# A change to a kernel

A Trainium2 kernel in Tile. Each change is traced through the code before it is run; then its result is given, and at the end why.

## The inputs

From the reference program:

~~~python
D_MODEL = 2048
BATCH = 1
SEQ = 256
DEPTH = 1
MIX_WIDTH = D_MODEL
ATTN_WIDTH = MIX_WIDTH // 2
CONV_WIDTH = MIX_WIDTH - ATTN_WIDTH
HEAD_DIM = 128
N_HEADS = ATTN_WIDTH // HEAD_DIM
CONV_GROUP = 128
N_CONV_GROUPS = CONV_WIDTH // CONV_GROUP
CONV_K = 3
IN_WIDTH = 3 * ATTN_WIDTH + 3 * CONV_WIDTH
MOBA_BLOCK = 256
MOBA_TOPK = 3
Q_CHUNK = 32
D_FF = 5632
FFN_CONV_K = 3
EPS = 1e-6
NEG_INF = -1e30
kernel_name = "hybrid_moba_shortconv_convffn_block"
_drawn_inputs = setup_inputs
def setup_inputs(seed: int = 0) -> dict:
    key = jax.random.key(seed)
    ks = jax.random.split(key, 20)
    f32 = jnp.float32
    nrm = lambda k, shape, s: jax.random.normal(k, shape, f32) * s
    gain = lambda k, shape: 1.0 + 0.02 * jax.random.normal(k, shape, f32)
    return {
        "x": jax.random.normal(ks[0], (BATCH, SEQ, D_MODEL), f32),
        "c": jax.random.normal(ks[1], (BATCH, D_MODEL), f32),
        "w_ada": nrm(ks[2], (DEPTH, D_MODEL, 6 * D_MODEL), 0.5 * D_MODEL ** -0.5),
        "b_ada": nrm(ks[3], (DEPTH, 6 * D_MODEL), 0.02),
        "norm1_g": gain(ks[4], (DEPTH, D_MODEL)),
        "w_in": nrm(ks[5], (DEPTH, D_MODEL, IN_WIDTH), D_MODEL ** -0.5),
        "q_norm_g": gain(ks[6], (DEPTH, HEAD_DIM)),
        "k_norm_g": gain(ks[7], (DEPTH, HEAD_DIM)),
        "conv_w": nrm(ks[8], (DEPTH, CONV_K, CONV_WIDTH), CONV_K ** -0.5),
        "conv_b": nrm(ks[9], (DEPTH, CONV_WIDTH), 0.02),
        "attn_out_g": gain(ks[10], (DEPTH, ATTN_WIDTH)),
        "conv_out_g": gain(ks[11], (DEPTH, CONV_WIDTH)),
        "w_out": nrm(ks[12], (DEPTH, MIX_WIDTH, D_MODEL), MIX_WIDTH ** -0.5),
        "norm2_g": gain(ks[13], (DEPTH, D_MODEL)),
        "w_ffn_up": nrm(ks[14], (DEPTH, D_MODEL, 2 * D_FF), D_MODEL ** -0.5),
        "ffn_conv_w": nrm(ks[15], (DEPTH, FFN_CONV_K, 2 * D_FF), FFN_CONV_K ** -0.5),
        "ffn_conv_b": nrm(ks[16], (DEPTH, 2 * D_FF), 0.02),
        "w_ffn_down": nrm(ks[17], (DEPTH, D_FF, D_MODEL), D_FF ** -0.5),
    }
def setup_inputs(seed=0):
    import zlib
    import numpy as np
    out = dict(_drawn_inputs(seed))
    spreads = {}
    factors = {'norm1_g': 7.366,
     'q_norm_g': 8.0,
     'k_norm_g': 8.0,
     'conv_b': 8.0,
     'attn_out_g': 8.0,
     'conv_out_g': 8.0,
     'norm2_g': 8.0,
     'ffn_conv_b': 8.0}
    for name, (base, spread) in spreads.items():
        noise = np.random.default_rng([zlib.crc32(name.encode()), seed]).standard_normal(out[name].shape)
        drawn = base * np.exp(spread * noise) if base else spread * noise
        out[name] = __import__('jax').numpy.asarray(drawn.astype(out[name].dtype))
    for name, factor in factors.items():
        out[name] = (out[name] * factor).astype(out[name].dtype)
    return out
~~~

## The kernel

This version passes the check below. Parts that the changes do not touch are left out, as marked.

~~~python
from contextlib import ExitStack
import concourse.bass as bass
import concourse.tile as tile
from concourse import mybir
from concourse.masks import make_identity
from concourse._compat import with_exitstack
F32 = mybir.dt.float32
F32R = mybir.dt.float32r
AF = mybir.ActivationFunctionType
ALU = mybir.AluOpType
AX = mybir.AxisListType
P = 128
D = 2048
S = 256
NK = D // P
ATT = 1024
HD = 128
NH = 8
DFF = 5632
EPS = 1e-6
SCALE = HD ** -0.5
# ... lines 22 to 39 stand in the diff
         [1, 2, 256, True, 1, 2], [4, 8, 512, False, 64, 8], [3, 0, 1024, False, 46, 10]],
 'bufs': [42, 6, 6, 3, 3],
 'turns': [['c', 0, 2], ['v', 0, 2], ['g', 0, 2], ['x', 0, 2], ['q', 0, 2], ['q', 2, 4], ['c', 2, 4], ['k', 0, 4],
           ['g', 2, 4], ['x', 2, 4], ['x', 4, 8], ['v', 2, 4], ['g1', 4, 8], ['k1', 4, 8], ['v0', 4, 8], ['c', 4, 8],
           ['g0', 4, 8], ['v1', 4, 8], ['q1', 4, 8], ['q0', 4, 16], ['k0', 4, 8], ['k0', 8, 16], ['v0', 8, 16],
           ['q1', 8, 12], ['q1', 12, 16], ['k1', 8, 16], ['v1', 8, 16], ['c0', 8, 16], ['x0', 8, 16], ['g0', 8, 16],
           ['x1', 8, 16], ['c1', 8, 16], ['g1', 8, 16]],
 'fill': [[3, 12]],
 'fill_at': [0, 14, 11],
 'tr3': 0,
 'keep': {},
 'taps': [1, 2, 22],
 'sslag': 1,
 'split': 8,
 'heads': [2, 8, 8, 4, 5, 5, 4, 4],
 'head_steps': [1, 1, 2, 3, 5],
 'conv': [[1, 3, 3, 3, 5, 8, 8, 8], [1, 2, 3, 2, 2, 3, 5, 5]],
 'qk': [[3, 5], [3, 7]],
 'norms': [52, 55],
 'x1': 47,
 'fcols': 14,
 'vload': 17,
 'slag': [[1, 3], [4, 9]],
 'hold': [1, 1, 0],
 'evac': [1, 1, 1],
 'sq': [5, 8, 2],
# ... lines 66 to 72 stand in the diff
         'qk_norm': 0,
         'out_norm': 0,
         'cols': -1,
         'conv_q': 0,
         'att_q': -1,
         'up_gate': 2,
         'hold_a': 2,
         'spread': 1,
         'conv_m': 0,
         'ffn_cols': 0,
         'h_chunks': 1,
         'evac_a': 2,
         'evac_down': 0,
         'conv_p': 1,
         'up_conv': 2,
         'att_p': 0,
         'ss_part': 0,
         'up_sum': -1,
         'sq_out': -1,
         'att_s': -1,
         'tr_out': 1,
         'evac': 1,
         'qk_stat': 2,
         'load_x': 1,
         'att_t': 0,
         'att_o': 2,
         'gate_down': -1,
         'conv_g': 2,
         'conv_c': -1,
         'evac_in': 0,
         'qk_root': 0,
         'evac_out': -1,
         'bias': -1,
         'add_bias': -1,
         'up_silu': 2,
         'ss_cols': -1,
         'sum_rows': 1,
         'evac_sum': -1,
         'join_load': 1,
         'join_sum': 2},
 'up0': [[1, 2, 4], [0, 3, 4], [0, 2, 2], [0, 1, 3], [2, 2, 4], [2, 4, 6]],
 'la': 2,
 'near': 3,
# ... lines 116 to 122 stand in the diff
 'h_lag': 0,
# ... lines 124 to 133 stand in the diff
    tc: tile.TileContext,
    x, c, w_ada, b_ada, norm1_g, w_in, q_norm_g, k_norm_g, conv_w, conv_b,
    attn_out_g, conv_out_g, w_out, norm2_g, w_up, fcw, fcb, w_down, out,
):
    nc = tc.nc
    mm = nc.tensor.matmul
    act = nc.scalar.activation
    V = nc.vector
    const = ctx.enter_context(tc.tile_pool(name="const", bufs=1))
    sb = ctx.enter_context(tc.tile_pool(name="sb", bufs=1))
    ps = ctx.enter_context(tc.tile_pool(name="ps", bufs=1, space=bass.MemoryType.PSUM))
    ctx.enter_context(tc.manual_schedule())
    def bank(name):
        return ps.tile([P, 512], F32, tag="b", bufs=8, name=name)
    N_T2K, N_T1K, N_RAW, N_HL, N_T4K = CFG["bufs"]
    def t2k(name, dt=F32):
        return sb.tile([P, 512], dt, tag="t2k", bufs=N_T2K, name=name)
    def t1k(name, dt=F32):
        return sb.tile([P, 256], dt, tag="t1k", bufs=N_T1K, name=name)
    def small(n, name):
        return sb.tile([P, n], F32, tag="small", bufs=16, name=name, padded_shape=[P, 32])
    def t4k(name, dt=F32):
        return sb.tile([P, 1024], dt, tag="t4k", bufs=N_T4K, name=name)
    def rows(t, srcs, queue):
        at = 0
# ... lines 159 to 181 left out
    def to_cols(v, n, name):
# ... lines 183 to 185 left out
        act(t, p[:, :n], AF.Copy)
# ... lines 187 to 189 left out
        V.tensor_scalar(m, ss, scale, EPS, op0=ALU.mult, op1=ALU.add)
# ... lines 191 to 193 left out
        V.reciprocal(out=r, in_=t)
        V.scalar_tensor_tensor(out=t, in0=r, scalar=-0.5, in1=r, op0=ALU.mult, op1=ALU.mult)
        V.tensor_tensor(out=t, in0=t, in1=m, op=ALU.mult)
        V.scalar_tensor_tensor(out=r, in0=t, scalar=1.5, in1=r, op0=ALU.add, op1=ALU.mult)
# ... lines 198 to 202 left out
    def load_next():
        if not pending:
            return
        issue, key = pending.pop(0)
# ... lines 207 to 209 left out
        t = sb.tile([P, 4, 512], F32, tag="raw", bufs=N_RAW, name="raw")
        issue(t)
        ready.append((key, t))
    def take(key):
        n = [k for k, _ in ready].index(key)
        return ready.pop(n)[1]
# ... lines 216 to 230 left out
    held = []
    def weight_sums(n):
        t = take(("w", n))
        V.tensor_tensor(out=t[:, 1::2], in0=t[:, 1:3], in1=t[:, 3:4].to_broadcast([P, 2, 512]), op=ALU.add)
        V.tensor_tensor(out=t[:, 2], in0=t[:, 1], in1=t[:, 2], op=ALU.add)
        V.tensor_tensor(out=t[:, 0], in0=t[:, 0], in1=t[:, 2], op=ALU.add)
        held.append(t)
    def split_hi(i, gate=None):
        half = slots[i][1]
        t = held.pop(0) if half == "B" else take(("w", i))
        n = {"A": 3, "B": 4}.get(half, half)
        if gate is not None:
            w = t[:, :n]
            V.tensor_tensor(out=w, in0=w, in1=gB[gate].unsqueeze(1).to_broadcast([P, n, 512]), op=ALU.mult)
        hi = sb.tile([P, 4, 512], F32R, tag="hi", bufs=N_HL, name="hi")
        act(hi[:, :n], t[:, :n], AF.Copy)
        halfway.append((t, hi, n))
    def split_lo():
        t, hi, n = halfway.pop(0)
        lo = sb.tile([P, 4, 512], F32R, tag="lo", bufs=N_HL, name="lo")
        V.tensor_tensor(out=lo[:, :n], in0=t[:, :n], in1=hi[:, :n].bitcast(F32), op=ALU.subtract)
        splits.append((hi, lo))
        load_next()
    csil = const.tile([P, NK], F32, name="csil")
    crep = const.tile([P, NK, 32], F32, name="crep")
    A1 = const.tile([P, NK], F32, name="A1")
    B1 = const.tile([P, NK], F32, name="B1")
    A2 = const.tile([P, NK], F32, name="A2")
    B2 = const.tile([P, NK], F32, name="B2")
    class Ada:
        def __init__(self, part, c0, n, pe):
            self.part, self.c0, self.n, self.pe = part, c0, n, pe
            self.rows = 2048 // n
            self.tiles = NK // self.rows
# ... lines 265 to 274 left out
        def home(self):
            what = f"ada{self.part}_{self.c0}"
            self.acc = sb.tile([P, 4, 512], F32, tag="raw", bufs=N_RAW, name=what).rearrange("p a b -> p (a b)")
# ... lines 278 to 282 left out
        def consume(self, r):
            t = self.view(take((self, r)))
            if r == 0 and self.acc is None:
                what = f"ada{self.part}_{self.c0}"
                self.acc = (bank(what) if self.pe else t4k(what) if self.n > 512 else t2k(what))[:, :self.n]
            for j in range(self.rows):
# ... lines 289 to 294 left out
                elif i == 0 and self.n <= 1024:
# ... lines 296 to 300 left out
        def gate(self):
            return self.part in (G1, G2)
        def evac(self):
            if self.pe:
                ev = t2k(f"adae{self.part}_{self.c0}")[:, :self.n]
                act(ev, self.acc, AF.Copy)
                self.acc = ev
        def sum_rows(self):
# ... lines 309 to 313 left out
            r = t2k(f"adar{self.part}")
            act(r, p, AF.Copy)
# ... lines 316 to 323 left out
        def cols(self, bare=False):
            m = self.nch
            z = small(8, "adaz")[:, :m]
            for h in range(0, m, 4):
                n = min(4, m - h)
                p = bank(f"adac{self.part}_{self.c0}")
# ... lines 330 to 335 left out
                else:
                    for k in range(n):
                        act(self.acc[:, (h + k) * P:(h + k + 1) * P], p[:, k * P:(k + 1) * P], AF.Copy,
                            accum_out=z[:, h + k:h + k + 1])
            done.update((self.part, self.c0 + k) for k in range(m))
            b = bcol[:, self.part * NK + self.c0:self.part * NK + self.c0 + m]
# ... lines 342 to 346 left out
            else:
                A, g = (A1, g1n) if self.part == SC1 else (A2, gain["n2"])
                V.scalar_tensor_tensor(out=z, in0=z, scalar=1.0, in1=b, op0=ALU.add, op1=ALU.add)
                V.tensor_tensor(out=A[:, s], in0=z, in1=g[:, s], op=ALU.mult)
    gsum = nc.dram_tensor("gate_sums", (2, D), F32, kind="Internal").ap()
    gB = {}
    slots, tasks, extra = [], {}, {}
    def at(i, f, *a):
        tasks.setdefault(i, []).append((CFG["cls"].get(f.__name__, 0), f, a))
# ... lines 356 to 366 left out
    def mm_tok(key, hi, lo, kts, nk, first, last, by_t=False, halves=False):
        if first:
            mainp[key] = [bank(f"m{key}{t}") for t in range(3 if halves else 2)]
        parts = [(0, 0, slice(0, 512))]
        parts += [(1, 1, slice(0, 256)), (1, 2, slice(256, 512))] if halves else [(1, 1, slice(0, 512))]
        order = [(low, k, *p) for low in (False, True) for k in range(nk) for p in parts]
        if by_t:
            order = [e for p in parts for e in order if e[3] == p[1]]
        for low, k, t, i, s in order:
            o = mainp[key][i][:, :s.stop - s.start]
            a, b = (v[:, t * P:(t + 1) * P] for v in kts[k])
            if low:
                mm(o, a, lo[:, k, s], start=False, stop=(last and k == nk - 1))
# ... lines 380 to 382 left out
    def evac_in(f):
        if in_last.get(f) == now[0]:
            done.add(f)
        for t in range(2):
            p = mainp[f][t]
            if (f, t) not in pacc:
                pacc[f, t] = t2k(f"pa_{f}{t}")
                act(pacc[f, t], p, AF.Copy)
# ... lines 391 to 404 left out
    for f, ka, kb in CFG["turns"]:
        fs, step = ((f,), 4) if f in COL else ((f + "0", f + "1"), 2)
        for g in fs:
            assert upto.get(g, 0) == ka
            upto[g] = kb
        turns += [(fs, k) for k in range(ka, kb, step)]
    assert len(upto) == 12 and set(upto.values()) == {16}
    uses = {}
    for i, (fs, _) in enumerate(turns):
        for f in fs:
            uses.setdefault(f, []).append(i)
    for i, (fs, k) in enumerate(turns):
        def near(f, d):
            u = uses[f]
            n = u.index(i) + d
            return 0 <= n < len(u) and abs(u[n] - i) <= CFG["keep"].get(f, CFG["near"])
        def go(hi, lo, fs=fs, k=k, new=[not near(f, -1) for f in fs], end=[not near(f, 1) for f in fs]):
            m = 4 // len(fs)
            for h, f in enumerate(fs):
                mm_tok(f, hi[:, h::len(fs)], lo[:, h::len(fs)], [hT[k + j] for j in range(m)], m, new[h], end[h])
        def go_first(hi, lo, fs=fs, end=[not near(f, 1) for f in fs]):
            for f in fs:
                mainp[f] = [bank(f"m{f}{t}") for t in range(2)]
            for low in (False, True):
                for k in range(2):
                    for h, f in enumerate(fs):
                        for v in hT[k][:1 if low else 2]:
                            for t in range(2):
                                mm(mainp[f][t], v[:, t * P:(t + 1) * P], (lo if low else hi)[:, 2 * k + h],
                                   start=k == 0 and not low and v is hT[k][0], stop=low and k == 1 and end[0])
        slots.append((pair_load(k, fs[0]) if len(fs) == 2 else w_load(w_in, k, 4, [(COL[fs[0]] * 512, 512)]), 4,
                      go if i else go_first))
        for f in fs:
            if not near(f, 1):
                at(len(slots), evac_in, f)
            if i == uses[f][-1]:
                in_last[f] = len(slots)
    N_IN = len(slots)
# ... lines 443 to 446 left out
    def load_x():
        for t in range(2):
            for f in range(4):
                x1[t, f] = t2k(f"x1_{t}{f}")
                nc.sync.dma_start(x1[t, f], x[0, t * P:(t + 1) * P, f * 512:(f + 1) * 512])
    def evac_a(f):
        done.add("ea")
        for t in range(2):
            y = t2k(f"y{f}{t}")
            V.scalar_tensor_tensor(out=y, in0=mainp["A", f][t], scalar=rAC["A"][:, t:t + 1], in1=gB[G1, f],
# ... lines 457 to 459 left out
    def hold_a(f):
        assert ("A", f) in done
        for t in range(2):
            ya[t, f] = t2k(f"y{f}{t}")
            act(ya[t, f], mainp["A", f][t], AF.Copy, scale=rAC["A"][:, t:t + 1])
    def evac_out(f):
        assert ("C", f) in done
# ... lines 467 to 473 left out
    def sq_out(f):
        assert f"ev{f}" in done
        done.add(f"sq{f}")
        for t in range(2):
            act(t2k("x1s"), x1[t, f], AF.Square, accum_out=ss2[:, f, t:t + 1])
    def rows_of(t, f):
        return out[0, t * P:(t + 1) * P, f * 512:(f + 1) * 512]
    def spill(f):
        assert f"sq{f}" in done and f"tr{f}" in done
        for t in range(2):
            nc.scalar.dma_start(rows_of(t, f), x1.pop((t, f)))
    def unspill(f):
        for t in range(2):
            x1[t, f] = t2k(f"x1_{t}{f}")
            nc.sync.dma_start(x1[t, f], rows_of(t, f))
    def tr_out(f):
        assert f"ev{f}" in done
        done.add(f"tr{f}")
        for h in range(2):
# ... lines 493 to 497 left out
            x1T[f * 2 + h] = t2k(f"x1T{f}{h}")
            act(x1T[f * 2 + h], p, AF.Copy)
    def ss_part():
        assert {"sq0", "sq1", "sq2"} <= done
        done.add("part")
        V.tensor_reduce(out=ss2[:, 3], in_=ss2[:, :3].rearrange("p f t -> p t f"), axis=AX.X, op=ALU.add)
        V.tensor_scalar(ss2[:, 3], ss2[:, 3], 1.0 / D, EPS, op0=ALU.mult, op1=ALU.add)
        act(small(2, "pre"), ss2[:, 3], AF.Sqrt)
    seq = [(g, part, k) for part, k0 in (("A", 0), ("C", 8)) for k in (k0, k0 + 4) for g in (0, 1)]
    seq += [(g, part, k) for g in (2, 3) for part, k0 in (("A", 0), ("C", 8)) for k in (k0, k0 + 4)]
    for n, (f, part, k) in enumerate(seq):
        def go(hi, lo, part=part, f=f, k=k, tf=n == len(seq) - 1):
# ... lines 510 to 512 left out
        slots.append((w_load(w_out, k, 4, [(f * 512, 512)]), 4, go))
        i = len(slots)
        if f < 3 and k == 4:
            at(i + CFG["hold"][f], hold_a, f)
        elif f < 3 and k == 12:
# ... lines 518 to 520 left out
        elif f == 3 and k == 4:
            at(i, evac_a, f)
            at(i + CFG["part"], ss_part)
    N_OUT = len(slots)
    h2T, gT, zp = {}, {}, {}
    nrm = {}
    def evac_c(f):
        assert "ea" in done and "part" in done
# ... lines 529 to 531 left out
        y = [t2k(f"z{f}{t}") for t in range(2)]
        def one(t, s, i):
# ... lines 534 to 539 left out
            act(t2k("x1s")[:, s], x1[t, f][:, s], AF.Square, accum_out=q[:, i:i + 1])
# ... lines 541 to 557 left out
    def norm2():
        assert {"tr0", "tr1", "ev3"} <= done
# ... lines 560 to 567 left out
        ks = list(range(cut[0]))
        h2_chunks(ks[:2], p[:, :256])
        act(rB[0], p[:, :256], AF.Copy)
# ... lines 571 to 574 left out
    def h2_chunks(ks, rB):
        assert all((part, c) in done for part in (SC2, SH2) for c in ks)
# ... lines 577 to 579 left out
        for n in range(len(ks) + 1):
            if n < len(ks):
# ... lines 582 to 585 left out
                h2T[k] = t2k(f"h2_{k}", F32R)
                act(h2T[k][:, :256], t, AF.Identity, bias=B2[:, k:k + 1])
            if n:
                k = ks[n - 1]
                V.scalar_tensor_tensor(out=h2T[k][:, 256:], in0=ts[k], scalar=B2[:, k:k + 1],
                                       in1=h2T[k][:, :256].bitcast(F32), op0=ALU.add, op1=ALU.subtract)
        us = {}
        for n in range(len(wide) // 2 + 1):
            if n < len(wide) // 2:
                k = wide[2 * n]
                u = us[k] = t2k("h2f")
# ... lines 597 to 603 left out
                act(h[:, :, 0], pair(u), AF.Copy)
                us[k] = u, h
            if n:
                k = wide[2 * n - 2]
                u, h = us[k]
                V.tensor_tensor(out=h[:, :, 1], in0=pair(u), in1=h[:, :, 0].bitcast(F32), op=ALU.subtract)
# ... lines 610 to 618 left out
    def conv3(b, y, w, bias, i, taps):
# ... lines 620 to 622 left out
        for d in (1, 2):
# ... lines 624 to 628 left out
            else:
                z = t2k("tap")
                for j in range(2):
                    s = slice(j * 256, j * 256 + 256)
                    act(z[:, s], b[:, s], AF.Copy, scale=w[2 - d][:, i + j:i + j + 1])
                V.tensor_tensor(out=pair(y)[:, :, d:], in0=pair(z)[:, :, :256 - d], in1=pair(y)[:, :, d:], op=ALU.add)
    ub, uy = {}, {}
    def up_sum(grp, one):
        new = grp not in ub
        if one:
            if new:
                ub[grp] = [t2k(f"ub{grp}") for _ in range(2)]
            for ft in range(4):
                p, d = zp[grp][ft][:, :256], ub[grp][ft // 2][:, (ft % 2) * 256:(ft % 2) * 256 + 256]
                if new:
                    act(d, p, AF.Copy)
                else:
                    V.tensor_tensor(out=d, in0=p, in1=d, op=ALU.add)
            del zp[grp]
            return
        c = [t2k(f"ub{grp}") for _ in range(2)]
        for ft in range(4):
            act(c[ft // 2][:, (ft % 2) * 256:(ft % 2) * 256 + 256], zp[grp][ft][:, 256:], AF.Copy)
        for ft in range(4):
            d = c[ft // 2][:, (ft % 2) * 256:(ft % 2) * 256 + 256]
            V.tensor_tensor(out=d, in0=zp[grp][ft][:, :256], in1=d, op=ALU.add)
        if new:
            ub[grp] = c
        else:
            for a, b in zip(ub[grp], c):
                V.tensor_tensor(out=a, in0=a, in1=b, op=ALU.add)
        del zp[grp]
    def up_conv(grp):
        uy[grp] = [t2k(f"uy{grp}") for _ in range(2)]
        for w in range(2):
            conv3(ub[grp][w], uy[grp][w], fcols[:3], fcols[3], w * 44 + 2 * grp, CFG["taps"][1] if grp < CFG["taps"][2] else 0)
        del ub[grp]
# ... lines 666 to 700 stand in the diff
        return f >= CFG["fold"]
    def evac_down(f):
        assert f"gd{f}" in done
        for t in range(2):
            y = t2k(f"d{f}{t}")
            w = 256 if f == 3 and t == 1 else 512
            for h in range(0, 512, w):
                s = slice(h, h + w)
                p = mainp["D", f][t + h // 256]
                if fold(f):
                    V.tensor_tensor(out=y[:, s], in0=p[:, :w], in1=x1[t, f][:, s], op=ALU.add)
                else:
                    V.tensor_tensor(out=y[:, s], in0=p[:, :w], in1=gB[G2, f][:, s], op=ALU.mult)
                    V.tensor_tensor(out=y[:, s], in0=y[:, s], in1=x1[t, f][:, s], op=ALU.add)
                nc.sync.dma_start(rows_of(t, f)[:, s], y[:, s])
    def gate_down(f):
        done.add(f"gd{f}")
        for t in range(2):
            V.tensor_tensor(out=dacc[t, f], in0=dacc[t, f], in1=gB[G2, f], op=ALU.mult)
            V.tensor_tensor(out=x1[t, f], in0=dacc[t, f], in1=x1[t, f], op=ALU.add)
    scr = nc.dram_tensor("down_sums", (2, 8, P, 512), F32, kind="Internal").ap()
    begun, summed = set(), set()
    def evac_sum(seg, cp, j):
        p, y = mainp["U", seg, cp][j], t2k("pu")
        if j in CFG["unit_act"]:
            act(y, p, AF.Copy)
        else:
            V.tensor_copy(y, p)
        if (cp, j) in summed:
            nc.gpsimd.dma_start(scr[cp, j], y, accum_op=ALU.add)
        else:
            nc.gpsimd.dma_start(scr[cp, j], y)
        summed.add((cp, j))
    joined = {}
    def join_load(cp):
        joined[cp] = [t2k("ju") if (cp, j) in summed else None for j in range(8)]
        for j, y in enumerate(joined[cp]):
            if y is not None:
                nc.sync.dma_start(y, scr[cp, j])
    def join_sum(cp):
        p2, q3, p1, q4, q7, q6, q5, x22 = joined.pop(cp)
        sub, add = ALU.subtract, ALU.add
        if p1 is not None:
# ... lines 744 to 746 left out
            if x22 is None:
# ... lines 748 to 750 left out
        for t, n, y in ((0, 0, p2), (0, 1, q3), (1, 0, q4), (1, 1, x22)):
            dacc[t, 2 * cp + n] = y
    STD = {(0, 0): 0, (0, 1): 1, (1, 0): 3, (1, 1): 7}
    USE = {"s": (0, 1, 3, 7), "A": (0, 1, 2), "B": (3, 4, 5, 6)}
    def down_std(seg, cp, grp, ends):
        def go(hi, lo):
            for low in (False, True):
                for k in range(2):
                    for n in range(2):
                        for t in range(2):
                            j = STD[t, n]
                            key = seg, cp, j
                            a, b = (v[:, t * P:(t + 1) * P] for v in gT[2 * grp + k])
                            if low:
                                mm(bank_of(key), a, lo[:, 2 * k + n], start=False, stop=j in ends and k == 1)
                            else:
                                mm(bank_of(key), a, hi[:, 2 * k + n], start=key not in begun, stop=False)
                                begun.add(key)
                                mm(bank_of(key), b, hi[:, 2 * k + n], start=False, stop=False)
        return go
    def down_unit(seg, cp, grp, half, ends):
        def go(hi, lo):
            st = (gU if half == "B" else gA)[grp]
            for low in (False, True):
                for n, j in enumerate(USE[half]):
                    key, (a, b) = (seg, cp, j), st[n]
                    if low:
                        mm(bank_of(key), a, lo[:, n], start=False, stop=j in ends)
                    else:
                        mm(bank_of(key), a, hi[:, n], start=key not in begun, stop=False)
                        begun.add(key)
                        mm(bank_of(key), b, hi[:, n], start=False, stop=False)
        return go
    def bank_of(key):
        seg, cp, j = key
        m = mainp.setdefault(("U", seg, cp), {})
# ... lines 787 to 793 stand in the diff
                w = w_down[0, :, cp * 1024:(cp + 1) * 1024]
                nc.sync.dma_start(t[:, :2].rearrange("p a b -> p (a b)"), w[2 * grp * P:(2 * grp + 1) * P])
                nc.sync.dma_start(t[:, 2], w[(2 * grp + 1) * P:(2 * grp + 2) * P, :512])
                return
            nc.sync.dma_start(t.rearrange("p (k h) f -> p k (h f)", k=2),
                              w_down[0, 2 * grp * P:(2 * grp + 2) * P, cp * 1024:(cp + 1) * 1024]
                              .rearrange("(k p) f -> p k f", p=P))
        return issue
    cut = [CFG["split"]]
    UP_SLOTS, LATE = [], set()
    def up_slots(grp, ka, kb, one, hold, between=lambda n: None):
        for k in range(ka, kb, 4):
# ... lines 806 to 813 stand in the diff
                            o, a = zp[grp][ft][:, :256], slice(ft * P, (ft + 1) * P)
                            for w, v in ((hi, 0), (hi, 1), (lo, 0)):
                                mm(o, w[:, j, a], h2T[k + j][:, v * 256:v * 256 + 256],
                                   start=begins and j == 0 and w is hi and not v,
                                   stop=ends and j == 3 and w is lo)
                    return
                wide = [e + (1,) for e in order]
                low = [e + (0,) for e in order]
                if begins and ends:
                    run = wide[:4] + low + wide[4:]
                elif begins or not ends and k // 4 % 2 == 0:
                    run = wide + low
                else:
                    run = low + wide
                for j, ft, w in run:
                    if w:
                        mm(zp[grp][ft], hi[:, j, ft * P:(ft + 1) * P], h2T[k + j],
                           start=begins and j == 0, stop=ends and j == 3)
                    else:
                        mm(zp[grp][ft][:, :256], lo[:, j, ft * P:(ft + 1) * P], h2T[k + j][:, :256],
                           start=False, stop=False)
            UP_SLOTS.append(len(slots))
            slots.append((w_load(w_up, k, 4, [(grp * 256, 256), (DFF + grp * 256, 256)]), 4, go))
            if k + 4 == kb:
                at(len(slots), up_sum, grp, one)
            between(k // 4)
        if kb == NK:
            lag = CFG["up0"][grp] if grp < len(CFG["up0"]) else [0, 1, 1] if grp == 21 else CFG["up"]
            for n, f in zip(lag, (up_conv, up_silu, up_gate)):
# ... lines 843 to 852 stand in the diff
            for j in USE[half]:
# ... lines 854 to 866 stand in the diff
        for grp in range(*a):
            ka, kb = {"a": (0, CFG["split"]), "b": (CFG["split"], NK), "u": (0, NK)}[what]
            up_slots(grp, ka, kb, what == "a" and grp < CFG["direct"], 0)
    for f in range(4):
        at(len(slots) + CFG["gate"][f], gate_down, f)
        at(len(slots) + CFG["back"][f], unspill, f)
    for cp in range(2):
        at(len(slots) + CFG["join"][cp][0], join_load, cp)
        at(len(slots) + CFG["join"][cp][1], join_sum, cp)
    ka, kb = 2 * CFG["last"], DFF // P
    parts = []
    for f in range(0, 4, 2):
        k = ka
        for n in CFG["cut"]:
# ... lines 881 to 886 stand in the diff
            mm_tok(("D", f), hi, lo, [gT[k + j] for j in range(n)], n, k == ka, last, last, f == 3)
        if fold(f):
            gated[len(slots)] = (G2, f)
        slots.append((w_load(w_down, k, n, [(f * 512, 512)]), n, go))
        if k + n == kb:
            at(len(slots), evac_down, f)
    ready_at = {}
    def spread_loads(g, a, span, late=0):
        for r in range(g.tiles):
            s = a + (r // 2 * 2 if (g.part, g.c0) in CFG["twos"] else r) * span // g.tiles
            if g.part == G2:
                s = UP_SLOTS[CFG["gate_rows"][r]]
            extra.setdefault(s, []).append((g, r))
        at(s + 1, g.evac)
        s += late
        if g.gate():
            assert g.n == D
            at(s + CFG["slag"][g.part == G2][0], g.sum_rows)
            at(s + CFG["slag"][g.part == G2][1], g.spread)
        else:
            at(s + 2, g.cols)
        ready_at.update({(g.part, g.c0 + k): s + 2 for k in range(g.nch)})
    ada_init = [Ada(SC1, 0, 256, True), Ada(SH1, 0, 256, True)]
    def h_chunks(ks):
        assert all((part, k) in done for k in ks for part in (SC1, SH1))
        for k in ks[::2]:
            t, hi, lo = t2k("hf"), t2k(f"h{k}", F32R), t2k(f"hl{k}", F32R)
# ... lines 914 to 917 left out
            act(hi, t, AF.Copy)
            V.tensor_tensor(out=lo, in0=t, in1=hi.bitcast(F32), op=ALU.subtract)
# ... lines 920 to 926 left out
    for i, (g, r) in enumerate(fill):
# ... lines 928 to 937 left out
    for k in range(2, NK):
# ... lines 939 to 941 left out
    for k in range(cut[0], NK, 4):
# ... lines 943 to 949 left out
    def qk_stat(f):
        which, half = f[0], int(f[1])
        done.add(f + "s")
        assert f in done
        for t in range(2):
            y = t2k("sqj")
# ... lines 956 to 962 left out
    def qk_root(half):
        assert f"q{half}s" in done and f"k{half}s" in done
        rs[half] = rsqrt_a(qk_rs(half)[0], 16, 1.0 / HD)
    def qk_norm(half):
# ... lines 967 to 970 left out
        for t in range(2):
            i = col("k", t, 4 * half)
            for j in range(4):
                y = pacc[f"k{half}", t][:, j * HD:(j + 1) * HD]
                act(y, y, AF.Copy, scale=rqk[:, i + j:i + j + 1])
    att = {}
    ssC = const.tile([P, 2], F32, name="ssC")
    def att_t(h):
        assert f"qk{h // 4}" in done
        p = bank(f"at{h}")
        for i, w in enumerate("qk"):
# ... lines 982 to 985 left out
        act(qT, p[:, :256], AF.Copy, scale=gain["q"])
        act(kT, p[:, 256:], AF.Copy, scale=gain["k"])
        att[h] = [qT, kT]
    def att_s(h):
# ... lines 990 to 995 left out
        s = t2k("s")[:, :384]
        m, z = small(2, "m"), small(2, "z")
        V.reduce_max(out=m[:, 0:1], in_=p[:, :128], axis=AX.X)
        V.reduce_max(out=m[:, 1:2], in_=p[:, 128:384], axis=AX.X)
        i, j = (col("q", t, h) for t in range(2))
        V.scalar_tensor_tensor(out=m, in0=m, scalar=-1.0, in1=rqk[:, i:j + 1:j - i], op0=ALU.mult, op1=ALU.mult)
# ... lines 1002 to 1004 left out
    def att_n(h):
        s, z, _ = att[h]
        r = small(2, "r")
        V.reciprocal(out=r, in_=z)
        act(s[:, :128], s[:, :128], AF.Copy, scale=r[:, 0:1])
        act(s[:, 128:], s[:, 128:], AF.Copy, scale=r[:, 1:2])
        att[h] = (s,)
    def att_p(h):
# ... lines 1013 to 1016 left out
        pt = t2k("pt")[:, :384]
        act(pt, p[:, :384], AF.Copy)
        att[h] = pt, None, None, None
    def att_o(h):
        assert f"v{h // 4}" in done
        pt, *_, none = att[h]
        assert none is None and len(_) == 2
# ... lines 1024 to 1028 left out
        if not both:
            two[h // 2] = t2k("my"), t2k("sq")
        y, q = two[h // 2]
        one = slice(h % 2 * 256, h % 2 * 256 + 256)
        act(y[:, one], p[:, :256], AF.Copy, scale=gain["A"][:, h:h + 1])
        act(q[:, one], p[:, :256], AF.Square)
        if both:
            hi, lo = t2k("mixh", F32R), t2k("mixl", F32R)
            act(hi, y, AF.Copy)
            V.tensor_tensor(out=lo, in0=y, in1=hi.bitcast(F32), op=ALU.subtract)
            for j, s in enumerate((slice(0, 256), slice(256, 512))):
                mixT[h // 2 * 2 + j] = hi[:, s], lo[:, s]
    sums, two = {}, {}
    def ss_cols(w):
# ... lines 1043 to 1048 left out
        V.tensor_copy(ssA if w == "A" else ssC, p[:, :2])
        done.add("ss" + w)
    def add_square(w, q, first, last):
# ... lines 1052 to 1054 left out
        V.tensor_tensor(out=sums[w], in0=sums[w], in1=q, op=ALU.add)
        if last:
# ... lines 1057 to 1060 left out
    def att_q(h):
        assert h % 2 and h in mixT and h - 1 in mixT
        done.update((f"ss{h - 1}", f"ss{h}"))
        add_square("A", two[h // 2][1], len([1 for g in range(8) if f"ss{g}" in done]) == 2,
                   all(f"ss{g}" in done for g in range(8)))
    def out_norm(w, s):
        assert "ss" + w in done
# ... lines 1068 to 1070 left out
    for half in range(2):
# ... lines 1072 to 1077 left out
        for j in range(4):
            h = 4 * half + j
            for i, f in zip([0] + CFG["head_steps"], (att_t, att_s, att_n, att_p, att_o, att_q)):
                if f is not att_q:
                    at(n + CFG["heads"][h] + i, f, h)
                elif j % 2:
                    at(n + max(CFG["heads"][h - 1:h + 1]) + i, f, h)
    at(CFG["norms"][0], out_norm, "A", ssA)
    cv, cq = {}, {}
    def conv_p(half):
        assert f"c{half}" in done and f"x{half}" in done
# ... lines 1089 to 1099 left out
    def conv_c(half, h):
        assert f"p{half}" in done
        p, c = t2k("cp"), t2k("cv")
        act(p, tr_tok(f"c{half}", h), AF.Copy)
# ... lines 1104 to 1106 left out
    def conv_g(half, h):
        assert f"g{half}" in done
        done.add(f"gm{half}{h}")
        V.tensor_tensor(out=cv[half, h], in0=tr_tok(f"g{half}", h), in1=cv[half, h], op=ALU.mult)
    def conv_m(half, h):
        assert f"gm{half}{h}" in done
        c = cv.pop((half, h))
        hi, lo, y = t2k("mixh", F32R), t2k("mixl", F32R), t2k("my")
        for k in range(2):
            i, s = 4 * half + 2 * h + k, slice(k * 256, (k + 1) * 256)
            act(y[:, s], c[:, s], AF.Copy, scale=gain["C"][:, i:i + 1])
            mixT[8 + i] = hi[:, s], lo[:, s]
        act(hi, y, AF.Copy)
        act(c, c, AF.Square)
        V.tensor_tensor(out=lo, in0=y, in1=hi.bitcast(F32), op=ALU.subtract)
        cq[half, h] = c
    def conv_q(half):
        done.add(f"cq{half}")
        for h in range(2):
            add_square("C", cq.pop((half, h)), half == 0 and h == 0, half == 1 and h == 1)
    for half in range(2):
        xl, gl = max(in_last[f"x{half}"], in_last[f"c{half}"]), in_last[f"g{half}"]
        o = CFG["conv"][half]
        at(xl + o[0], conv_p, half)
        at(xl + o[1], conv_c, half, 0)
        at(xl + o[2], conv_c, half, 1)
        at(gl + o[3], conv_g, half, 0)
        at(gl + o[4], conv_g, half, 1)
        at(gl + o[5], conv_m, half, 0)
        at(gl + o[6], conv_m, half, 1)
        at(gl + o[7], conv_q, half)
    at(CFG["norms"][1], out_norm, "C", ssC)
# ... lines 1139 to 1151 stand in the diff
            want(e[1])
        if e[0] == "w":
            want(slots[e[1]][0], e)
        else:
            want(e[1].want(e[2]), e[1:])
    xr = []
    for t in range(2):
        r = sb.tile([P, 4, 512], F32, tag="hi", bufs=N_HL, name="xr").rearrange("p a b -> p (a b)")
        nc.sync.dma_start(r, x[0, t * P:(t + 1) * P, :])
        xr.append(r)
    for _ in range(N_RAW):
        load_next()
    ccol = to_cols(vc, 16, "ccol")
    act(csil, ccol, AF.Silu)
    V.tensor_copy(crep, csil.unsqueeze(2).to_broadcast([P, NK, 32]))
    s2 = small(2, "n1t")
    junk = sb.tile([P, 4, 512], F32, tag="lo", bufs=N_HL, name="j1").rearrange("p a b -> p (a b)")
    for t in range(2):
        act(junk, xr[t], AF.Square, accum_out=s2[:, t:t + 1])
    xnT, xnP = {}, {}
    def xn_tr(*js, ts=(0, 1)):
        for t in ts:
# ... lines 1174 to 1184 left out
    rsqrt(r1, s2, 2, 1.0 / D)
# ... lines 1186 to 1192 left out
    act(rT, pr[:, :256], AF.Copy)
    def xn_norm(*js):
        for j in js:
            xnT[j] = t2k(f"xnT{j}")
            V.tensor_tensor(out=xnT[j].rearrange("p (k t) -> p k t", k=2), in0=xnP.pop(j).rearrange("p (k t) -> p k t", k=2),
# ... lines 1198 to 1210 left out
    hi, lo = (sb.tile([P, 4, 512], F32R, tag=g, bufs=N_HL, name=g) for g in ("hi", "lo"))
    parts = [(slice(2 * k, 2 * k + 2), t1k("hf"), t2k(f"h{k}", F32R)) for k in range(2)]
    b1 = SH1 * NK
    for k, (s, h, hk) in enumerate(parts):
# ... lines 1215 to 1217 left out
    s = parts[0][0]
    if CFG["first_hi"]:
        V.tensor_copy(hi[:, s], w[:, s])
    else:
        act(hi[:, s], w[:, s], AF.Copy)
    z, _ = ada_init[1].cols(True)
    for k, (s, h, hk) in enumerate(parts):
        act(hT[k][0], h, AF.Identity, bias=z[:, k:k + 1])
        if not k:
            act(hi[:, parts[1][0]], w[:, parts[1][0]], AF.Copy)
    for k, (s, h, hk) in enumerate(parts):
        V.scalar_tensor_tensor(out=hT[k][1], in0=h, scalar=z[:, k:k + 1], in1=hT[k][0].bitcast(F32),
                               op0=ALU.add, op1=ALU.subtract)
    for s, _, _ in parts:
        V.tensor_tensor(out=lo[:, s], in0=w[:, s], in1=hi[:, s].bitcast(F32), op=ALU.subtract)
    splits.append((hi, lo))
    load_next()
    split_hi(1)
    split_lo()
    vecs = []
    def load_v():
        v1, vf = t1k("v1")[:, :P], t2k("vf")
        rows(v1, [(by_p(norm2_g[0]), 16), (conv_w[0].rearrange("k (r p) -> (k r) p", p=P), 24),
                  (by_p(conv_b[0]), 8), (by_p(attn_out_g[0]), 8), (by_p(conv_out_g[0]), 8),
                  (q_norm_g, 1), (k_norm_g, 1)], nc.gpsimd)
        vecs.append(v1)
        for k, src in enumerate((fcw[0, 0], fcw[0, 1], fcw[0, 2], fcb[0])):
            vecs.append(vf[:, k * P:(k + 1) * P])
            rows(vecs[-1], [(by_p(src), 88)], nc.gpsimd)
    fcols, gain = [], {}
    def ffn_cols():
        v1c = to_cols(vecs[0], 66, "v1c")
        gain.update(n2=v1c[:, 0:16], cw=[v1c[:, 16 + 8 * k:24 + 8 * k] for k in range(3)], cb=v1c[:, 40:48],
                    A=v1c[:, 48:56], C=v1c[:, 56:64], q=v1c[:, 64:65], k=v1c[:, 65:66])
        for k, v in enumerate(vecs[1:]):
            fcols.append(to_cols(v, 88, f"fc{k}"))
# ... lines 1254 to 1275 stand in the diff
        hi, lo = splits.pop(0)
# ... lines 1277 to 1286 stand in the diff
_INS = ['x', 'c', 'w_ada', 'b_ada', 'norm1_g', 'w_in', 'q_norm_g', 'k_norm_g', 'conv_w', 'conv_b',
        'attn_out_g', 'conv_out_g', 'w_out', 'norm2_g', 'w_ffn_up', 'ffn_conv_w', 'ffn_conv_b',
        'w_ffn_down']
_OUTS = [((1, 256, 2048), 'float32')]
def kernel(**inputs):
    import numpy as _np
    import concourse.bacc as _bacc
    import concourse.tile as _tile
    from concourse import mybir as _mybir
    from concourse.bass_utils import run_bass_kernel_spmd as _run
    nc = _bacc.Bacc("TRN2", target_bir_lowering=False, num_devices=1)
    arrays, args = {}, []
    for name in _INS:
        a = _np.ascontiguousarray(inputs[name])
        arrays[f"in_{name}_dram"] = a
        args.append(nc.dram_tensor(f"in_{name}_dram", a.shape, _mybir.dt.from_np(a.dtype), kind="ExternalInput").ap())
    for i, (shape, dtype) in enumerate(_OUTS):
        dt = _mybir.dt.from_np(_np.dtype(dtype))
        args.append(nc.dram_tensor(f"out_{i}_dram", shape, dt, kind="ExternalOutput").ap())
    with _tile.TileContext(nc) as tc:
        tile_block(tc, *args)
    r = _run(nc, [arrays], core_ids=[0])
    got = tuple(r.results[0][f"out_{i}_dram"] for i in range(len(_OUTS)))
    return got[0]
~~~

## The check

Each version is built for the chip and then run in the instruction-level simulator with its race detector on. The run must end, and the outputs must be finite and agree with the reference within bounds. A version can fail by a data race, a semaphore race, a deadlock, NaN or inf, wrong values, a read of memory that it has not written, or a refusal by the build. The simulator fills memory that was never written with NaN and refuses most reads of bytes that still belong to an earlier tile. Tile gives a tile its slot at its first write; tiles of one tag take their slots in the order in which the code first writes them, while other ready work may be reordered; a deadlock over slots is found when the kernel is built.

## Change 1, to the kernel above

~~~diff
--- before.py
+++ after.py
@@ -22,18 +22,14 @@
 NEG = -1e30
 SH1, SC1, G1, SH2, SC2, G2 = range(6)
 CFG = {'plan': [['a', 0, 6], ['b', 0, 6],
-          ['x', [6, 7, 8, 9], [0, 1, 2, 3], [[0, 'A'], [1, 'A'], [0, 'B'], [1, 'B']],
-           [[1, 2, 3, 3], [1, 2, 3, 3], [1, 2, 3, 3], [1, 2, 3, 3]]],
-          ['x', [10, 11, 12, 13], [4, 5, 6, 7], [[0, 'A'], [1, 'A'], [0, 'B'], [1, 'B']],
-           [[1, 2, 3, 3], [1, 2, 3, 3], [1, 2, 3, 3], [1, 2, 3, 3]]],
-          ['x', [14, 15, 16, 17], [8, 9, 10, 11], [[0, 'A'], [1, 'A'], [0, 'B'], [1, 'B']],
-           [[1, 2, 3, 3], [1, 2, 3, 3], [1, 2, 3, 3], [1, 2, 3, 3]]],
-          ['x', [18, 19, 20, 21], [12, 13, 14, 15], [[0, 'A'], [1, 'A'], [0, 'B'], [1, 'B']],
-           [[1, 2, 3, 3], [1, 2, 3, 3], [1, 2, 3, 3], [1, 2, 3, 3]]]],
- 'last': 16,
- 'gate_rows': [24, 26, 28, 30, 40, 42, 44, 46, 56, 58, 60, 62, 72, 74, 76, 78],
+          ['x', [6, 7, 8, 9, 10, 11, 12, 13, 14, 15, 16, 17, 18, 19, 20, 21],
+           [[0, 1, 2, 3], [4, 5, 6, 7], [8, 9, 10, 11]], [[0, 'A'], [1, 'A'], [0, 'B'], [1, 'B']],
+           [[1, 2, 3], [1, 2, 3], [1, 2, 3], [1, 2, 3], [1, 2, 3], [1, 2, 3], [1, 2, 3], [1, 2, 3], [1, 2, 3],
+            [1, 2, 3], [1, 2, 3], [1, 2, 3], [1, 2, 3], [1, 2, 3], [1, 2, 3], [1, 2, 3]]]],
+ 'last': 12,
+ 'gate_rows': [24, 28, 32, 36, 40, 44, 48, 52, 56, 60, 64, 68, 72, 76, 80, 84],
  'unit_act': [0, 1, 2, 3, 4, 5, 6, 7],
- 'join': [[2, 3], [4, 6]],
+ 'join': [[-8, -6], [4, 6]],
  'ada': [[0, 2, 256, False, 0, 5], [2, 0, 2048, False, 26, 22], [5, 0, 2048, False, 40, 32],
          [0, 8, 512, True, 11, 12], [3, 8, 512, False, 55, 7], [4, 0, 1024, False, 23, 22], [0, 4, 512, True, 4, 6],
          [0, 12, 512, False, 17, 4], [1, 4, 512, False, 3, 7], [4, 12, 512, False, 67, 8], [1, 8, 1024, False, 9, 8],
@@ -66,7 +62,7 @@
  'tr': [4, 7, 3],
  'part': 2,
  'up': [0, 1, 3],
- 'gate': [4, 5, 8, 9],
+ 'gate': [4, 5, 12, 13],
  'cls': {'add': 2,
          'h2_rest': 1,
          'att_n': 1,
@@ -116,7 +112,7 @@
  'h2_wide': 12,
  'direct': 4,
  'spill': [8, 3],
- 'back': [1, 2, 5, 6],
+ 'back': [1, 2, 9, 10],
  'x_first': [1, 2, 3, 4, 6, 8, 9, 10, 11, 12, 13, 14, 18, 20, 21, 22, 26, 27, 30, 31, 34, 37, 42, 43, 44, 45, 47, 48,
              49, 50, 51, 53, 56, 60, 61, 62, 65, 66, 67, 69, 74, 80, 82],
  'h_act': True,
@@ -124,10 +120,11 @@
  'hi_late': [1, 2, 3, 9, 11, 12, 17, 18, 19, 20, 22, 23, 28, 30, 31, 39, 42, 44, 45, 47, 49, 51, 53, 54, 56, 57, 59,
              61, 65, 66, 70, 71, 72, 76, 77, 78, 79, 80, 82, 83],
  'first_hi': True,
- 'cut': [4, 4, 4],
+ 'cut': [4, 4, 4, 4, 4],
  'fold': 3,
  'twos': [],
- 'part_lead': [2, 2]}
+ 'part_lead': [4, 3, 2],
+ 'far': None}
 @with_exitstack
 def tile_block(
     ctx: ExitStack,
@@ -666,35 +663,35 @@
     def up_silu(grp):
         act(uy[grp][0], uy[grp][0], AF.Silu)
     gW, gS, gA, gU = {}, {}, {}, {}
-    def part_a(grp):
-        g, q = gW.pop(grp), t2k(f"gs{grp}")
+    def part_s(grp):
+        g, q = gW[grp], t2k(f"gs{grp}")
         gv, qv = (v.rearrange("p (b t) -> p b t", b=4) for v in (g, q))
         V.tensor_tensor(out=qv[:, :2], in0=gv[:, 1:3], in1=gv[:, 3:4].to_broadcast([P, 2, P]), op=ALU.subtract)
         V.tensor_tensor(out=qv[:, 2], in0=gv[:, 2], in1=qv[:, 0], op=ALU.add)
         V.tensor_tensor(out=gv[:, 3], in0=gv[:, 0], in1=qv[:, 2], op=ALU.subtract)
         act(qv[:, 3], gv[:, 1], AF.Copy)
         gS[grp] = q
-        a12, _, a11, s4 = split_gate(g, grp)
-        gA[grp] = a12, s4, a11
-    def part_b(grp):
-        s1, s3, s2, a22 = split_gate(gS.pop(grp), grp)
-        gU[grp] = a22, s3, s2, s1
-    def split_gate(g, grp):
-        hi, lo = t2k(f"gh{grp}", F32R), t2k(f"gl{grp}", F32R)
-        act(hi, g, AF.Copy)
+    rounded = {}
+    def part_hi(grp, half):
+        g = gS[grp] if half == "B" else gW[grp]
+        rounded[grp] = t2k(f"gh{grp}", F32R)
+        act(rounded[grp], g, AF.Copy)
+    def part_lo(grp, half):
+        g = gS.pop(grp) if half == "B" else gW.pop(grp)
+        hi, lo = rounded.pop(grp), t2k(f"gl{grp}", F32R)
         V.tensor_tensor(out=lo, in0=g, in1=hi.bitcast(F32), op=ALU.subtract)
-        return [(hi[:, j * P:(j + 1) * P], lo[:, j * P:(j + 1) * P]) for j in range(4)]
+        v = [(hi[:, j * P:(j + 1) * P], lo[:, j * P:(j + 1) * P]) for j in range(4)]
+        if half == "A":
+            gA[grp] = v[0], v[3], v[2]
+        elif half == "B":
+            gU[grp] = v[3], v[1], v[2], v[0]
+        else:
+            for j in range(2):
+                gT[2 * grp + j] = (hi[:, j * 256:(j + 1) * 256], lo[:, j * 256:(j + 1) * 256])
     def up_gate(grp):
         g, u = uy.pop(grp)
         V.tensor_tensor(out=g, in0=g, in1=u, op=ALU.mult)
-        if grp in UNITS:
-            gW[grp] = g
-            return
-        hi, lo = t2k(f"gh{grp}", F32R), t2k(f"gl{grp}", F32R)
-        act(hi, g, AF.Copy)
-        V.tensor_tensor(out=lo, in0=g, in1=hi.bitcast(F32), op=ALU.subtract)
-        for j in range(2):
-            gT[2 * grp + j] = (hi[:, j * 256:(j + 1) * 256], lo[:, j * 256:(j + 1) * 256])
+        gW[grp] = g
     dacc = {}
     gated = {}
     def fold(f):
@@ -787,7 +784,7 @@
         if j not in m:
             m[j] = bank(f"u{j}")
         return m[j]
-    UNITS = {grp for ph in CFG["plan"] if ph[0] == "x" for grp in ph[2]}
+    UNITS = {grp for ph in CFG["plan"] if ph[0] == "x" for batch in ph[2] for grp in batch}
     def pair_w(grp, cp, half=None):
         def issue(t):
             if half == "A":
@@ -806,8 +803,10 @@
             def go(hi, lo, k=k):
                 if k == ka:
                     zp[grp] = [bank(f"z{grp}_{ft}") for ft in range(4)]
+                begins, ends = k == ka, k + 4 == kb
                 order = [(j, ft) for j in range(4) for ft in range(4)]
-                begins, ends = k == ka, k + 4 == kb
+                if kb - ka == NK and (begins or ends):
+                    order = [(j, ft) for ft in range(4) for j in range(4)]
                 if one:
                     for j in range(4):
                         for ft in range(4):
@@ -843,10 +842,12 @@
                 at(UP_SLOTS[-1] + 1 + hold + n, f, grp)
     def half_slot(seg, cp, half, grp, end):
         n = len(slots)
-        if half == "A" and not cp:
-            at(n - CFG["part_lead"][0], part_a, grp)
-        elif half == "B" and not cp:
-            at(n - CFG["part_lead"][1], part_b, grp)
+        if not cp:
+            ls, lh, ll = CFG["part_lead"]
+            if half == "A":
+                at(n - ls, part_s, grp)
+            at(n - lh, part_hi, grp, half)
+            at(n - ll, part_lo, grp, half)
         slots.append((pair_w(grp, cp, half), half, down_unit(seg, cp, grp, half, USE[half] if end else ())))
         if end:
             LATE.add(len(slots))
@@ -854,13 +855,14 @@
                 at(len(slots), evac_sum, seg, cp, j)
     for n, (what, *a) in enumerate(CFG["plan"]):
         if what == "x":
-            ups, batch, sets, places = a
-            todo = [(cp, half, grp, grp == batch[-1]) for cp, half in sets for grp in batch]
+            ups, batches, sets, places = a
+            todo = [(b, cp, half, grp, grp == batch[-1]) for b, batch in enumerate(batches)
+                    for cp, half in sets for grp in batch]
             for i, grp in enumerate(ups):
                 def between(k):
                     for m in range(places[i].count(k)):
-                        cp, half, b, end = todo.pop(0)
-                        half_slot(n, cp, half, b, end)
+                        if todo:
+                            half_slot(*todo.pop(0))
                 up_slots(grp, 0, NK, False, 0, between)
             assert not todo
             continue
@@ -881,6 +883,12 @@
             parts += [(f, k, n), (f + 1, k, n)]
             k += n
         assert k == kb
+    LAST0 = len(slots)
+    for grp in range(CFG["last"], DFF // P // 2):
+        n = len(slots) + next(i for i, (f, k, m) in enumerate(parts) if k <= 2 * grp < k + m)
+        ls, lh, ll = CFG["part_lead"]
+        at(n - lh, part_hi, grp, "s")
+        at(n - ll, part_lo, grp, "s")
     for f, k, n in parts:
         def go(hi, lo, f=f, k=k, n=n):
             last = k + n == kb
@@ -1139,13 +1147,17 @@
     at(CFG["x1"], load_x)
     LA = CFG["la"]
     consume = []
+    FAR = CFG["far"]
+    def ahead(i):
+        a, b = (n + LA + (FAR is not None and n > FAR) for n in (i, i + 1))
+        return [n for n in range(a, b) if n < len(slots)]
     steps = [("a", g, r) for g in ada_init for r in range(g.tiles)]
     consume += steps + [("w", 0), ("w", 1)]
     for i in range(len(slots)):
         if i == N_OUT:
             consume += [("a", g, r) for g, r in fill_a + fill_b]
         e = [("a", g, r) for g, r in extra.get(i, [])]
-        w = [("w", i + LA)] if i + LA < len(slots) else []
+        w = [("w", n) for n in ahead(i)]
         consume += e + w if i in CFG["x_first"] else w + e
     for e in consume:
         if e[0] == "a" and e[2] == 0 and e[1].n > 1024:
@@ -1254,22 +1266,23 @@
     at(CFG["vload"], load_v)
     at(CFG["vload"] + CFG["fcols"], ffn_cols)
     for i in range(len(slots)):
-        more = i + LA < len(slots)
         hi_late = i == N_OUT or i in CFG["hi_late"] or i in LATE
         last = i in CFG["x_first"]
-        if more and not hi_late and not last:
-            split_hi(i + LA, gated.get(i + LA))
+        if not hi_late and not last:
+            for n in ahead(i):
+                split_hi(n, gated.get(n))
         now[0] = i
         todo = sorted(tasks.pop(i, []), key=lambda e: e[0])
         for c, f, a in todo:
             if c < 2:
                 f(*a)
-        if more and hi_late and not last:
-            split_hi(i + LA, gated.get(i + LA))
-        if more and not last:
-            split_lo()
-            if i + LA + 1 < len(slots) and slots[i + LA + 1][1] == "B":
-                weight_sums(i + LA + 1)
+        if not last:
+            for n in ahead(i):
+                if hi_late:
+                    split_hi(n, gated.get(n))
+                split_lo()
+                if n + 1 < len(slots) and slots[n + 1][1] == "B":
+                    weight_sums(n + 1)
         for c, f, a in todo:
             if c == 2:
                 f(*a)
@@ -1277,10 +1290,11 @@
         slots[i][2](hi, lo)
         for g, r in extra.get(i, []):
             g.consume(r)
-        if more and last:
-            split_hi(i + LA, gated.get(i + LA))
-            split_lo()
-            assert i + LA + 1 >= len(slots) or slots[i + LA + 1][1] != "B"
+        if last:
+            for n in ahead(i):
+                split_hi(n, gated.get(n))
+                split_lo()
+                assert n + 1 >= len(slots) or slots[n + 1][1] != "B"
     for i in sorted(tasks):
         for _, f, a in sorted(tasks[i], key=lambda e: e[0]):
             f(*a)
~~~

### Trace

1. The hunks, in order.
 - `plan`: four `x` phases become one with 16 ups, three batches of four groups and three half slots per up. `last` goes 16→12, and `gate_rows`, `join`, `gate`, `back` and `cut` move.
 - `part_lead` grows to three leads, and `far` is None.
 - `part_a`/`part_b`/`split_gate` become `part_s`/`part_hi`/`part_lo`. `up_gate` now only stores `gW`. All tiles are tag `t2k`.
 - `UNITS` walks the batches.
 - `up_slots` reorders the first and last matmuls of a full up (tag `b`, 8 banks).
 - `half_slot` and the plan loop are rewritten. `seg` is now the batch number.
 - `LAST0` schedules the "s" splits for groups 12 to 21.
 - `ahead` replaces the single look-ahead in both the consume list and the slot loop.

2. `ahead(i)` with FAR None: `a, b = i + LA, i + 1 + LA`, so the list is `[i+2]`, or empty past the end. For i=0 this is [2]; for the last two slots it is empty. The order split_hi, tasks, split_lo and weight_sums matches the removed lines. This closes.

3. Half-slot count. There are 3 batches × 4 sets × 4 groups = 48 entries. `places` gives one half after k//4 = 1, 2 and 3 for 16 ups, also 48, so `assert not todo` holds. An up now occupies seven slots: k0, k1, h, k2, h, k3, h.

4. Names. For group 0, half A: `part_s` at n-4 reads `gW[0]`, writes its block 3 and stores `gS`. `part_hi` at n-3 writes `rounded[0]`. `part_lo` at n-2 pops both and fills `gA[0]` with blocks 0, 3, 2. The old `a12, _, a11, s4` with `gA = a12, s4, a11` also used blocks 0, 3, 2. For B, blocks 3, 1, 2, 0 correspond to a22, s3, s2, s1. All four blocks of `q` are written: three by V, one by `act`. The names close.

5. Tail groups. `cut` sums to 20, and ka = 24, kb = 44, so `assert k == kb` holds. Groups 12 and 13 lie in parts 0 to 3, with splits at LAST0-3 and LAST0-2 or a slot or two later. Group 21 has k=42, whose first part is index 8, so its split falls at LAST0+5. Its `up_gate` runs near the end of the ups with lag [0,1,1]. Is `gW[21]` stored in time? Its last up slot is LAST0-2, so the gate falls at about LAST0, before LAST0+5. Closed.

6. Reordered up matmuls. With `begins`, the order is ft-major and `run = wide[:4] + low + wide[4:]` needs both flags, which a full up never has. For k0, `wide + low` gives start at j=0 for each ft before any low on that bank. For k=12, even if `low` comes first, the bank was already started, and stop falls on wide j=3, the last write of that ft. Each ft has its own bank, so `first_mm` clears no other group. Closed.

7. Join. `join_load(0)` sits at len-8. Batch 2 set (0,'B') is halves 40 to 43; half 43 is the second half of up 20, and its evacuations are tasks of the next slot, k3 of up 20. Up 21 fills len-7 to len-1, half 44 is len-8, so that k3 is len-9. The load is written after the last accumulate into `scr`, and Tile orders the DRAM accesses. Closed.

8. PSUM banks in steady state. `bank` has `bufs=8`, which takes all eight 2 KiB banks. A up takes four `z` banks. A set 'A' takes three `u` banks, and 'B' takes four. Do sets that cross an up boundary overflow? Half 3 ends the first A after k1 of up 7; its `evac_sum` tasks run in the next slot, and half 4 first writes B one slot after that: 4+4 = 8. At the boundary, `up_sum` of the finished up runs in the slot of the third half, before the next k0 writes its four banks. These fit, with no bank spare while B spans an up.

9. Who else takes a bank in that time? `spread_loads` places `sum_rows` of G2 at `s + CFG["slag"][True][0]`, that is s+4, with s = `UP_SLOTS[CFG["gate_rows"][r]]` for the last row. `UP_SLOTS` has 12 + 12 entries before the x phase and 64 in it, so index 84 is k0 of up 21. From there: s is k0, s+1 k1, s+2 half 45, s+3 k2, s+4 half 46, s+5 k3, s+6 half 47. So `sum_rows` (class 1, run before the slot's matmuls) is written before half 46.

10. What is live at s+4? Up 21 has written its four `z` banks at k0, k1 and k2; `up_sum` comes only in the slot after k3, at s+6. Set (1,'B') of batch 2 is halves 44 to 47. Half 44 ran at the end of up 20 and started banks j = 3, 4, 5, 6, which `evac_sum` frees only after half 47. That makes eight live banks.

11. Does `sum_rows` need a ninth? Lines 309 to 313 are left out, but the visible `act(r, p, AF.Copy)` evacuates a `p`, as `to_cols` and `cols` do, here to a `t2k`, for a sum over partitions of `acc`. The only PSUM tag is `b`. The Trainium skill states that TensorE writes only to PSUM and that VectorE cannot reduce across partitions, so a `p` made by matmul is a bank. Whether `late` is nonzero for G2 is not printed; its default is 0, and spread at s+9 = LAST0+2 just precedes `gate_down` at LAST0+4, which fits 0.

12. Did the old placement avoid this? Old row 78 is k2 of up 19, and s+4 is the fourth half slot of that up. `up_sum` had freed four banks at s+3, and the set there was (1,'A') with three banks: 3+1 = 4. The new position has 8+1.

13. Can the ninth wait be satisfied? Its first matmul sits on the PE queue before half 46, k3 and half 47. A `z` bank is freed only after k3, and a `u` bank only after half 47. `tc.manual_schedule()` makes TensorE issue its instructions in the order written, so both releases lie behind the waiting instruction. The wait closes on itself.

14. The remaining places (`gated`, `UNITS`, DRAM spill times) show no other fault; the `t2k` total with 42 buffers cannot be formed from the printed lines. The forecast rests on step 13: a slot cycle over tag `b`, which would be met when the kernel is built, ahead of any numerical fault. The unseen allocation in `sum_rows` is the main doubt.

Verdict before the run: it deadlocks (chance of passing: 22 in 100).

### Result

The version deadlocked.

~~~text
DeadlockException: Deadlock detected!
Tile adab5_9523 (needed by I-9524, InstMatmult from kernel.py::309) is waiting for a slot of tag 'b' of pool 'ps' (bufs=8); all of that tag's slots are held by u3_9347, u4_9350, u5_9353, u6_9356, z21_0_9370, z21_1_9371, z21_2_9372, z21_3_9373.
Tile raw_9558 (needed by I-9559, InstDMACopy from kernel.py::217) is waiting for a slot of tag 'raw' (without tag= or offset=, a tile's tag is its name) of pool 'sb' (bufs=6); all of that tag's slots are held by ada5_0_4948, raw_9407, raw_9413, raw_9461, raw_9480, raw_9536.
If the tiles on a line above must be live at the same time, raise bufs= for their tag or give some of them another tag.
  line 1320, in kernel: with _tile.TileContext(nc) as tc:
~~~

## Trying a fix

Steps 9 to 13 found this fault: adab5_9523 at line 309 is the ninth bank that `sum_rows` needs at s+4, while u3 to u6 and z21_0 to z21_3 hold all eight. Moving only `sum_rows` to s+6 puts it after group 21's `up_sum`.

~~~diff
--- before.py
+++ after.py
@@ -56,5 +56,5 @@
  'fcols': 14,
  'vload': 17,
- 'slag': [[1, 3], [4, 9]],
+ 'slag': [[1, 3], [6, 9]],
  'hold': [1, 1, 0],
  'evac': [1, 1, 1],
~~~

At s+6 `up_sum` has class -1 and `sum_rows` class 1, so group 21's four z banks are released by work behind k3 only. Four u banks plus one make five. `spread` stays at s+9, before `gate_down` at LAST0+4. The accumulator keeps its raw slot, with five still circulating. The main risk is a t2k shortage in the tail: a count over printed lines stays within 42, but some users are left out. Chance of passing: 80 in 100.

The patched version passed the check.

The run confirms that with `sum_rows` at s+6 the version builds and agrees with the reference; it was not run on a chip. The patch cures the fault rather than quieting the check: the gate sum asks for its bank once `up_sum` of group 21 needs no further matmul. It gives up two slots of lead, from five to three, between `sum_rows` and `spread`. The forecast's "within 42" gives no terms, and the pass shows only that `t2k` fitted.

## Why change 1 failed

A tile needs a free slot of its tag, as the message says, and under `tc.manual_schedule()`, which makes TensorE issue its matmuls in the order written, a wait for one can end only if some release does not depend on matmuls written behind the waiting one. Before the change, `up_sum` had already freed the `z` banks when `sum_rows` came. The `raw` line is likely a consequence.

On a chip. The build stops while the instructions are being ordered, so no program exists and nothing reaches a chip.

The trace in hindsight. The forecast was right, and by the real cause. Steps 10 and 13 decided it.

Step 5 is false in "Groups 12 and 13 lie in parts 0 to 3": among the first ten parts, k=24 with four tiles is parts 0 and 1; parts 2 and 3 hold groups 14 and 15. Both groups' splits therefore fall at LAST0-3 and LAST0-2, not "a slot or two later". Its conclusion stands.

Step 8 is false in "half 4 first writes B": halves 4 to 7 are the set (1,'A'), which takes three banks, so the count there is 4+3 = 7, not 8. The first B is opened by half 8. That the sets fit across an up boundary still holds.

Step 11 rested on left-out lines and on `late` being 0. The result settles that `sum_rows` takes a bank by a matmul; it does not print `late`. Step 14's open `t2k` total is not settled for the failing version itself; the patched version, with the same 42 buffers and one `slag` entry moved, fits. The second wait, on `raw`, went unmentioned.

To carry over. When a change moves a task that takes a PSUM bank, or refills the slots around it, list the live banks at its new slot and check that some bank is free, or is freed without matmuls queued behind it.
